# A change to a kernel

A Trainium2 kernel in Tile. Each change is traced through the code before it is run; then its result is given, and at the end why.

## The inputs

From the reference program:

~~~python
D_MODEL = 1024
BATCH = 1
SEQ = 512
DEPTH = 1
CONV_WIDTH = 512
CONV_K = 31
HGRN_HEADS = 4
HGRN_DK = 128
HGRN_DV = 128
HGRN_KW = HGRN_HEADS * HGRN_DK
HGRN_VW = HGRN_HEADS * HGRN_DV
CHUNK = 64
MEM_LEN = 256
XA_HEADS = 4
XA_HEAD_DIM = D_MODEL // XA_HEADS
N_GROUPS = 4
EXPERTS_PER_GROUP = 8
N_EXPERTS = N_GROUPS * EXPERTS_PER_GROUP
TOP_K = 2
D_FF = 512
EPS = 1e-6
ROUTER_BIAS_SCALE = 0.01
_COLS = (CONV_WIDTH, CONV_WIDTH, HGRN_KW, HGRN_KW, HGRN_VW, HGRN_VW, D_MODEL, D_MODEL)
IN_COLS = sum(_COLS)
SPLITS = [sum(_COLS[:i]) for i in range(1, len(_COLS))]
kernel_name = 'hybrid_conv_hgrn2_xattn_hmoe_layer'
_drawn_inputs = setup_inputs
def setup_inputs(seed: int = 0) -> dict:
    key = jax.random.key(seed)
    ks = iter(jax.random.split(key, 32))
    def nrm(shape, fan_in):
        return jax.random.normal(next(ks), shape, jnp.float32) * (fan_in ** -0.5)
    def gain(shape):
        return 1.0 + 0.02 * jax.random.normal(next(ks), shape, jnp.float32)
    def small(shape, scale):
        return scale * jax.random.normal(next(ks), shape, jnp.float32)
    L = DEPTH
    return {
        'x': jax.random.normal(next(ks), (BATCH, SEQ, D_MODEL), jnp.float32),
        'mem': jax.random.normal(next(ks), (BATCH, MEM_LEN, D_MODEL), jnp.float32),
        'norm_mix_g': gain((L, D_MODEL)),
        'w_in': nrm((L, D_MODEL, IN_COLS), D_MODEL),
        'conv_w': nrm((L, CONV_K, CONV_WIDTH), CONV_K),
        'conv_b': small((L, CONV_WIDTH), 0.02),
        'conv_ln_g': gain((L, CONV_WIDTH)),
        'conv_ln_b': small((L, CONV_WIDTH), 0.02),
        'conv_w_out': nrm((L, CONV_WIDTH, D_MODEL), CONV_WIDTH),
        'hgrn_lb_logits': small((L + 1, HGRN_KW), 0.5),
        'hgrn_onorm_g': gain((L, HGRN_DV)),
        'hgrn_w_out': nrm((L, HGRN_VW, D_MODEL), HGRN_VW),
        'w_mix_out': nrm((L, D_MODEL, D_MODEL), D_MODEL),
        'norm_xa_g': gain((L, D_MODEL)),
        'norm_mem_g': gain((L, D_MODEL)),
        'xa_w_q': nrm((L, D_MODEL, D_MODEL), D_MODEL),
        'xa_w_k': nrm((L, D_MODEL, D_MODEL), D_MODEL),
        'xa_w_v': nrm((L, D_MODEL, D_MODEL), D_MODEL),
        'xa_w_o': nrm((L, D_MODEL, D_MODEL), D_MODEL),
        'norm_ffn_g': gain((L, D_MODEL)),
        'router_group_w': nrm((L, D_MODEL, N_GROUPS), D_MODEL),
        'router_group_b': small((L, N_GROUPS), ROUTER_BIAS_SCALE),
        'router_expert_w': nrm((L, D_MODEL, N_EXPERTS), D_MODEL),
        'router_expert_b': small((L, N_EXPERTS), ROUTER_BIAS_SCALE),
        'moe_w_gate': nrm((L, N_EXPERTS, D_MODEL, D_FF), D_MODEL),
        'moe_w_up': nrm((L, N_EXPERTS, D_MODEL, D_FF), D_MODEL),
        'moe_w_down': nrm((L, N_EXPERTS, D_FF, D_MODEL), D_FF),
        'final_norm_g': gain((D_MODEL,)),
    }
def setup_inputs(seed=0):
    import zlib
    import numpy as np
    out = dict(_drawn_inputs(seed))
    spreads = {}
    factors = {'norm_mix_g': 3.029,
     'conv_b': 2.827,
     'conv_ln_g': 12.345,
     'conv_ln_b': 14.28,
     'hgrn_onorm_g': 5.244,
     'norm_xa_g': 8.0,
     'norm_mem_g': 4.897,
     'router_group_b': 44.264,
     'router_expert_b': 38.504,
     'final_norm_g': 9.73,
     'norm_ffn_g': 8.0}
    for name, (base, spread) in spreads.items():
        noise = np.random.default_rng([zlib.crc32(name.encode()), seed]).standard_normal(out[name].shape)
        drawn = base * np.exp(spread * noise) if base else spread * noise
        out[name] = jnp.asarray(drawn.astype(out[name].dtype))
    for name, factor in factors.items():
        out[name] = (out[name] * factor).astype(out[name].dtype)
    return out
~~~

## The kernel

This version passes the check below. Parts that the changes do not touch are left out, as marked.

~~~python
from contextlib import ExitStack
import numpy as np
import concourse.bacc as bacc
import concourse.bass as bass
import concourse.tile as tile
from concourse import bass_utils, mybir
from concourse._compat import with_exitstack
from concourse.bass import ds
F32 = mybir.dt.float32
F32R = mybir.dt.float32r
BF16 = mybir.dt.bfloat16
I32 = mybir.dt.int32
U8 = mybir.dt.uint8
AF = mybir.ActivationFunctionType
OP = mybir.AluOpType
# ... lines 16 to 18 left out
EPS = 1e-6
BIG = 1e30
T = 512
D = 1024
NB = 4
# ... lines 24 to 27 left out
NE = 32
FF = 512
LEVELS = (64, 32, 16, 8, 4, 2, 1)
NST = 4
# ... lines 32 to 46 left out
def free_size(ap):
    return int(np.prod(ap.shape[1:]))
# ... lines 49 to 54 left out
def pe_cost(out, kw):
    n = free_size(out)
    if kw.get("lhsT") is not None and kw["lhsT"].dtype == F32R:
        return 0.42 * n if n >= 256 else 213
    return 1.68 * n if kw.get("lhsT") is not None else 110
@with_exitstack
def tile_layer(ctx, tc, x, mem, norm_mix_g, w_in, conv_w, conv_b, conv_ln_g, conv_ln_b, conv_w_out,
# ... lines 62 to 68 left out
    V, S, G, PE = meters
# ... lines 70 to 73 left out
    w_in, conv_w, conv_w_out = w_in[0], conv_w[0], conv_w_out[0]
    hgrn_w_out, w_mix_out = hgrn_w_out[0], w_mix_out[0]
    xa_w_q, xa_w_k, xa_w_v, xa_w_o = xa_w_q[0], xa_w_k[0], xa_w_v[0], xa_w_o[0]
    moe_w_gate, moe_w_up, moe_w_down = moe_w_gate[0], moe_w_up[0], moe_w_down[0]
    const = ctx.enter_context(tc.tile_pool(name="const", bufs=1))
    keep = ctx.enter_context(tc.tile_pool(name="keep", bufs=1))
    pool = ctx.enter_context(tc.tile_pool(name="pool", bufs=3))
    psum = ctx.enter_context(tc.tile_pool(name="psum", bufs=8, space=PSUM))
    ctx.enter_context(tc.manual_schedule())
    def unit(name, dt=F32):
# ... lines 84 to 91 stand in the diff
    def plan_t(w, c0, ncols, nk):
        for c in range(c0, c0 + ncols, 256):
            for k in range(0, nk, 4):
                plan.append((w, k, 4, c, 256))
    def plan_n(w, c0, ncols):
        for c in range(c0, c0 + ncols, 512):
            for k in range(0, 8, 2):
                plan.append((w, k, 2, c, 512))
    raws, splits, used = [], [], [0]
    RAW, SPL, WIDE = 4, 3, 16
    extra = []
    def push_raw():
        i = len(raws)
        w, k, nk, c, n = plan[i]
        if i < WIDE:
            if i % 2 == 0:
                raws.append(unit("raw2"))
            else:
                raws.append(raws[i - 1])
# ... lines 111 to 116 left out
        raw = pool.tile([128, 1024], F32, name="raw", tag="raw", bufs=2)
        nc.sync.dma_start(out=raw.rearrange("p (k c) -> p k c", k=nk),
                          in_=w[k * 128:(k + nk) * 128, c:c + n].rearrange("(k p) c -> p k c", p=128))
        raws.append(raw)
    def push_split(lo_eng=None):
# ... lines 122 to 125 left out
        hi, lo = q4("wh", F32R, "wh"), q4("wl", F32R, "wl")
        raw = raws[i][:, i % 2 * 1024:][:, :1024] if i < WIDE else raws[i]
        S.copy(out=hi, in_=raw)
        (lo_eng or (V if i < WIDE and i % 2 else G)).tensor_tensor(out=lo, in0=raw, in1=hi.bitcast(F32), op=OP.subtract)
        splits.append(tuple(t.rearrange("p (k c) -> p k c", k=nk) for t in (hi, lo)))
# ... lines 131 to 154 left out
    def step(t):
        try:
            t[1] = next(t[0]) or 0
# ... lines 158 to 162 left out
        while threads if t is None else t in threads:
            step(t or threads[0])
    def start_thread(gen):
        t = [gen, 0]
        threads.append(t)
# ... lines 168 to 171 left out
    def mm3(ps, a, b, start, stop):
        if len(b[0].shape) == 3:
            ps = ps.rearrange("p (b t) -> p b t", t=128)
        PE.matmul(ps, lhsT=a[0], rhs=b[0], start=start, stop=False)
        PE.matmul(ps, lhsT=a[0], rhs=b[1], start=False, stop=False)
        PE.matmul(ps, lhsT=a[1], rhs=b[0], start=False, stop=stop)
    def gemm_t(ncols, nk, act, n, evac, parts=1, mid=None):
        for c in range(0, ncols, 256):
            pss = [bank("pt") for _ in range(2)]
            ws = []
            for kh in range(nk // 4):
                ws.append(chunk(SPL if parts == 1 else 2))
                for f in range(2):
                    if parts == 1:
                        for kk in range(4):
                            k = kh * 4 + kk
                            mm3(pss[f][:, :n], [t[:, kk, f * 128:(f + 1) * 128] for t in ws[kh]], act(k),
# ... lines 189 to 194 left out
            if parts > 1:
                m = n // parts
                for q in range(parts):
                    for f in range(2):
                        for k in range(nk):
                            mm3(pss[f][:, q * m:(q + 1) * m],
                                [t[:, k % 4, f * 128:(f + 1) * 128] for t in ws[k // 4]],
# ... lines 202 to 206 left out
    def gemm_n(act, blocks, evac, stagger=False, mid=None, after={}):
        pss = [bank("pn") for _ in range(blocks)]
# ... lines 209 to 213 left out
        for j in range(2 if stagger else 4):
            w = chunk()
            for b in range(blocks):
# ... lines 217 to 220 left out
            if j in after:
                after[j]()
        if stagger:
            ws = [chunk(2), chunk(2)]
            for b in range(blocks):
                for j in range(2):
                    part(2 + j, ws[j], b)
                    if j == 0 and b == blocks - 1:
# ... lines 229 to 232 left out
                if b == blocks - 1:
                    ahead(used[0])
    plan_t(xa_w_k, 0, D, 8)
    plan_n(xa_w_v, 0, D)
# ... lines 237 to 243 left out
    plan_t(w_in, 6 * 512, 2 * D, 8)
    plan_t(hgrn_w_out, 0, D, 4)
    plan_t(conv_w_out, 0, D, 4)
    plan_n(w_mix_out, 0, D)
    plan_t(xa_w_q, 0, D, 8)
    plan_n(xa_w_o, 0, D)
    xs = keep.tile([128, NB, D], F32, name="xs")
    memx = unit("memx").rearrange("p (b d) -> p b d", b=2)
    grow = q4("grow")
# ... lines 253 to 255 left out
    for _ in range(2):
        push_raw()
    gmix = q4("gmix")
    extra.append(lambda: nc.sync.dma_start(out=gmix, in_=norm_mix_g.to_broadcast([128, D])))
    for b in range(NB):
        extra.append(lambda b=b: nc.sync.dma_start(out=xs[:, b, :], in_=x[b * 128:(b + 1) * 128, :]))
# ... lines 262 to 274 left out
    ident = const.tile([128, 128], F32, name="ident")
    G.affine_select(ident, ones, pattern=[[1, 128]], compare_op=OP.is_equal, fill=0.0, base=0,
                    channel_multiplier=-1)
    identr = const.tile([128, 128], F32R, name="identr")
    V.tensor_copy(out=identr, in_=ident)
    onesr = const.tile([128, 128], F32R, name="onesr")
    V.tensor_copy(out=onesr, in_=ones)
    st = const.tile([128, 96], F32, name="st")
    def rsqrt_steps(v, y, t):
        V.tensor_scalar(y.bitcast(I32), v.bitcast(I32), 1, None, op0=OP.arith_shift_right)
        yield
        V.tensor_scalar(y.bitcast(I32), y.bitcast(I32), -1.0, float(0x5F3759DF), op0=OP.mult, op1=OP.add)
        yield
        for _ in range(3):
            V.scalar_tensor_tensor(t, y, -0.5, v, op0=OP.mult, op1=OP.mult)
            yield
            V.tensor_tensor(out=t, in0=t, in1=y, op=OP.mult)
            yield
            V.scalar_tensor_tensor(y, t, 1.5, y, op0=OP.add, op1=OP.mult)
            yield
    def rsqrt(ssq, y, t, n):
        V.tensor_scalar(ssq, ssq, 1.0 / n, EPS, op0=OP.mult, op1=OP.add)
        for _ in rsqrt_steps(ssq, y, t):
            pass
    def rsqrt_col(v, y, t, p):
        V.tensor_scalar(y.bitcast(I32), v.bitcast(I32), 1, None, op0=OP.arith_shift_right)
        yield
        V.tensor_scalar(y.bitcast(I32), y.bitcast(I32), -1.0, float(0x5F3759DF), op0=OP.mult, op1=OP.add)
        yield
        V.scalar_tensor_tensor(t, y, v, y, op0=OP.mult, op1=OP.mult)
        yield
        V.tensor_scalar(t, t, -0.5, 1.5, op0=OP.mult, op1=OP.add)
        yield
        V.tensor_tensor(out=y, in0=y, in1=t, op=OP.mult)
        yield
        V.scalar_tensor_tensor(t, y, v, y, op0=OP.mult, op1=OP.mult)
        yield
        V.tensor_scalar(p, t, 0.375, -1.25, op0=OP.mult, op1=OP.add)
        yield
        V.tensor_scalar(p, p, t, 1.875, op0=OP.mult, op1=OP.add)
        yield
        V.tensor_tensor(out=y, in0=y, in1=p, op=OP.mult)
        yield
# ... lines 318 to 325 left out
        ps = bank("px")
# ... lines 327 to 329 left out
        S.copy(out=dst_h, in_=pv)
        V.tensor_tensor(out=dst_l, in0=pv, in1=dst_h.bitcast(F32), op=OP.subtract)
# ... lines 332 to 335 left out
    V.tensor_copy(out=gmem, in_=pg[:, :8])
    sq = [q4("sq") for _ in range(2)]
# ... lines 338 to 354 left out
    vec_at, at, small = {}, 0, []
# ... lines 356 to 390 left out
    def prepare():
        yield from until("x")
        yield 20000
        for b in range(NB):
            sq = q4("sq")
# ... lines 396 to 398 left out
        for b in range(NB):
# ... lines 400 to 402 left out
            for k2 in range(2):
                sl = slice(b * 128, (b + 1) * 128)
# ... lines 405 to 409 left out
        V.tensor_copy(out=vecs, in_=pv[:, :32])
        V.tensor_scalar(taps, pv[:, 128:128 + TAPS * 4], 0.5, None, op0=OP.mult)
        lbe = tmp[:, 384:400]
        V.tensor_tensor(out=lbe[:, 8:12], in0=vec("lb0", 0, 4), in1=vec("lb1", 0, 4), op=OP.max)
        V.tensor_tensor(out=lbe[:, 0:4], in0=vec("lb0", 0, 4), in1=lbe[:, 8:12], op=OP.subtract)
        V.tensor_tensor(out=lbe[:, 4:8], in0=vec("lb1", 0, 4), in1=lbe[:, 8:12], op=OP.subtract)
        S.activation(lbe[:, 0:8], lbe[:, 0:8], AF.Exp)
        V.tensor_tensor(out=lbe[:, 12:16], in0=lbe[:, 0:4], in1=lbe[:, 4:8], op=OP.add)
# ... lines 418 to 425 left out
        G.iota(prow, pattern=[[1, 128]], base=0, channel_multiplier=0)
        G.iota(pcol, pattern=[[0, 128]], base=0, channel_multiplier=1)
        xr = tmp[:, 768:896].bitcast(I32)
        V.tensor_tensor(out=xr, in0=pcol, in1=prow, op=OP.bitwise_xor)
        V.tensor_tensor(out=trib, in0=prow, in1=pcol, op=OP.is_ge)
        caus, half = tmp[:, 896:1024], tmp[:, 1024:1152]
        V.tensor_tensor(out=caus, in0=prow, in1=pcol, op=OP.is_gt)
# ... lines 433 to 436 left out
        V.tensor_copy(out=masks[:, 7, :], in_=ident)
# ... lines 438 to 447 left out
        G.iota(it1, pattern=[[1, 128]], base=1, channel_multiplier=0, allow_small_or_imprecise_dtypes=True)
        G.iota(dn, pattern=[[-1, 4]], base=4, channel_multiplier=0, allow_small_or_imprecise_dtypes=True)
        V.tensor_scalar(dn, dn, BIG, None, op0=OP.mult)
        G.iota(e_row, pattern=[[1, 32]], base=0, channel_multiplier=0, allow_small_or_imprecise_dtypes=True)
        G.iota(e_col, pattern=[[0, 1]], base=0, channel_multiplier=1)
# ... lines 453 to 456 left out
        V.tensor_copy(out=kc[:, 0:1], in_=kc[:, 6:7].bitcast(I32))
        V.tensor_scalar(kc[:, 2:3], kc[:, 0:1], -1.0, 32.0, op0=OP.mult, op1=OP.add)
        V.tensor_scalar(kc[:, 3:4], kc[:, 0:1], -1e6, 1e6 * NST, op0=OP.mult, op1=OP.add)
        V.tensor_tensor(out=kc[:, 2:3], in0=kc[:, 2:3], in1=kc[:, 3:4], op=OP.max)
        V.memset(R2, 0.0)
        V.tensor_tensor(out=wr, in0=wr, in1=vec("ffn", 0, 8)[:, :, None].to_broadcast([128, 8, 36]), op=OP.mult)
# ... lines 463 to 475 left out
        V.tensor_tensor(out=keyT[:, i, :], in0=ps, in1=rmem, op=OP.mult)
# ... lines 477 to 502 left out
    def hgrn_state():
# ... lines 504 to 507 left out
        sq = q4("sq")
        for b in range(NB):
            po = bank("po")
            for h in range(NH):
                sl = slice(h * 128, (h + 1) * 128)
# ... lines 513 to 516 left out
            if b < NB - 1:
# ... lines 518 to 524 left out
                for h in range(NH):
                    sl = slice(h * 128, (h + 1) * 128)
# ... lines 527 to 535 left out
            for h in range(NH):
                S.activation(sq[:, :128], oN[:, b, h * 128:(h + 1) * 128], AF.Square,
                             accum_out=ssq[:, b * 4 + h:b * 4 + h + 1])
            yield now()
        rsqrt(ssq, y, t, 4 * 128)
        V.tensor_scalar(y, y, 0.5, None, op0=OP.mult)
# ... lines 542 to 552 left out
            V.scalar_tensor_tensor(gT[:, h, :], ps, vec("on", 0), gT[:, h, :], op0=OP.mult, op1=OP.mult)
# ... lines 554 to 611 left out
        V.tensor_tensor(out=kevb, in0=cvb[:, :, 127:128].to_broadcast([128, 16, 128]), in1=cvb, op=OP.subtract)
        S.activation(ke, ke, AF.Exp)
        yield from scores(6, prev, prev, at)
        V.tensor_copy(out=elast, in_=qe.rearrange("p c (n t) -> p (c n) t", t=128)[:, :, 127])
        V.tensor_tensor(out=qe, in0=qe, in1=qT, op=OP.mult)
        yield
        V.tensor_tensor(out=ke, in0=ke, in1=kT, op=OP.mult)
# ... lines 619 to 625 left out
        ps = bank(name)
# ... lines 627 to 630 left out
    def conv():
# ... lines 632 to 654 left out
        S.activation(mu, pmu, AF.Copy, scale=1.0 / CW)
        sq = u4("sq")
# ... lines 657 to 668 left out
        V.tensor_copy(out=v, in_=pvar)
        yield
        V.tensor_scalar(v, v, 1.0 / CW, EPS, op0=OP.mult, op1=OP.add)
        V.tensor_scalar(y.bitcast(I32), v.bitcast(I32), 1, None, op0=OP.arith_shift_right)
        V.tensor_scalar(y.bitcast(I32), y.bitcast(I32), -1.0, float(0x5F3759DF), op0=OP.mult, op1=OP.add)
        yield
        for _ in range(3):
# ... lines 676 to 679 left out
        for c in range(6):
            if c < 4:
                V.tensor_tensor(out=cv[:, c, :], in0=cv[:, c, :], in1=y, op=OP.mult)
                V.tensor_scalar(cv[:, c, :], cv[:, c, :], hv[:, c:c + 1], hv[:, 4 + c:5 + c], op0=OP.mult, op1=OP.add)
                S.activation(sq[:, c, :], cv[:, c, :], AF.Tanh)
            if 0 < c < 5:
                V.scalar_tensor_tensor(cv[:, c - 1, :], sq[:, c - 1, :], 1.0, cv[:, c - 1, :], op0=OP.add, op1=OP.mult)
# ... lines 687 to 692 left out
    for c in range(2):
        def ev_cg(i, ps):
            S.activation(uT[:, 2 * c + i, :], ps, AF.Tanh, scale=0.5)
# ... lines 696 to 706 left out
    def ev_gate(i, ps):
# ... lines 708 to 710 left out
        S.activation(gates[w][i // 4][:, i % 4, :], ps, AF.Tanh, scale=0.5)
    gemm_t(2 * D, 8, act_h, T, ev_gate)
# ... lines 713 to 715 left out
        V.scalar_tensor_tensor(t, t, 1.0, ps, op0=OP.add, op1=OP.mult)
    gemm_t(D, 4, lambda k: (ohl[0][:, k, :], ohl[1][:, k, :]), T, ev_rec)
    drain()
    mT = act_pair("m")
    def ev_conv(i, ps):
        t0, t1 = (gates[w][i // 4][:, i % 4, :] for w in range(2))
        V.scalar_tensor_tensor(t0, t0, 1.0, ps, op0=OP.add, op1=OP.mult)
        V.tensor_tensor(out=t0, in0=t0, in1=t1, op=OP.add)
        h, l = (mT[j][i // 4][:, i % 4, :] for j in range(2))
        S.copy(out=h, in_=t0)
        G.tensor_tensor(out=l, in0=t0, in1=h.bitcast(F32), op=OP.subtract)
    gemm_t(D, 4, lambda k: (chl[0][:, k, :], chl[1][:, k, :]), T, ev_conv)
    gxa = q4("gxa")
    nc.sync.dma_start(out=gxa, in_=norm_xa_g.to_broadcast([128, D]))
    h2T = [[unit("h2", F32R).rearrange("p (b k t) -> p b k t", b=4, k=4) for _ in range(2)] for _ in range(2)]
    def resid(b, c, ps, half, col):
        t = xs[:, b, c * 512:(c + 1) * 512]
        V.scalar_tensor_tensor(t, ps, half, t, op0=OP.mult, op1=OP.add)
        sq = q4("sq")
        S.activation(sq[:, :512], t, AF.Square, accum_out=st[:, col + 4 * c + b:col + 4 * c + b + 1])
    xg = [unit("xg").rearrange("p (b d) -> p b d", b=NB) for _ in range(2)]
# ... lines 737 to 741 left out
    def h2_first():
        for b in range(NB):
            gained(b, 0, G)
        yield now() + 5000
        for b in range(NB):
            h2_piece(b, 0)
            yield now()
    gemm_n(taker(mT), NB, lambda b, ps: resid(b, 0, ps, 0.5, 64))
# ... lines 750 to 756 left out
    def split_kv(h):
        t = unit("kv", F32R).rearrange("p (i two m) -> p i two m", i=4, two=2)
# ... lines 759 to 763 left out
    gemm_n(taker(mT), NB, ev_mix, stagger=True)
    drain()
    dump("x1", xs)
    rq, nrq = st[:, 80:84], st[:, 84:88]
    def rest_of_h2():
        h2_piece(3, 1)
        V.tensor_tensor(out=st[:, 64:68], in0=st[:, 64:68], in1=st[:, 68:72], op=OP.add)
        rsqrt(st[:, 64:68], rq, st[:, 72:76], D)
        V.tensor_scalar(nrq, rq, -1.0 / 16.0, None, op0=OP.mult)
        V.tensor_scalar(rq, rq, 1.0 / 16.0, None, op0=OP.mult)
    mx, sm = st[:, 0:16], st[:, 16:32]
# ... lines 775 to 778 left out
    def scores(h, q2):
        Ps = q4("P").rearrange("p (b m) -> p b m", b=4)
        for b2 in range(2):
            ps = bank("psc")
# ... lines 783 to 791 left out
            for j in range(2):
                b = b2 * 2 + j
                S.activation(Ps[:, b, :], pv3[:, j, :], AF.Exp, scale=rq[:, b:b + 1],
                             bias=mx[:, a + j:a + j + 1], accum_out=sm[:, a + j:a + j + 1])
        V.reciprocal(sm[:, h * 4:h * 4 + 4], sm[:, h * 4:h * 4 + 4])
        V.tensor_tensor(out=Ps, in0=Ps,
                        in1=sm[:, h * 4:h * 4 + 4, None].to_broadcast([128, 4, 256]), op=OP.mult)
        return Ps
    def probs_t(h, Ps):
        PT[h] = unit("PT", F32R).rearrange("p (i c t) -> p i c t", i=2, c=2)
        for mc in range(2):
            ps = bank("ppt")
            for b in range(NB):
                PE.transpose(ps[:, b * 128:(b + 1) * 128], Ps[:, b, mc * 128:(mc + 1) * 128], ident)
            S.copy(out=PT[h][:, 0, mc, :], in_=ps)
            V.tensor_tensor(out=PT[h][:, 1, mc, :], in0=ps, in1=PT[h][:, 0, mc, :].bitcast(F32), op=OP.subtract)
    def pv_out(h):
        for k in range(2):
            i = h * 2 + k
            ps = bank("pot")
# ... lines 812 to 818 left out
    for h in range(NH):
        q2 = [q4("q2", F32R).rearrange("p (k t) -> p k t", k=2) for _ in range(2)]
# ... lines 821 to 829 left out
        Ps[h] = scores(h, q2)
        if h < NH - 1:
            split_kv(h + 1)
        if h > 0:
            pv_out(h - 1)
    eviews = [w.rearrange("e (p k) c -> e p (k c)", k=k) for w, k in ((moe_w_gate, 8), (moe_w_up, 8), (moe_w_down, 4))]
    heavy = [[(NE - 1 - i, 32), (NST + i, 96)] for i in range(HEAVY)]
    mids = [*range(2, NST), *range(NST + HEAVY, NST + HEAVY + MIDS)]
    light = list(range(NST + HEAVY + MIDS, NE - HEAVY))
    triple = [[(mids[i], 64), (light[2 * i], 32), (light[2 * i + 1], 32)] for i in range(len(light) // 2)]
# ... lines 840 to 846 stand in the diff
        res, s0 = [], 0
        for j, (o, cap) in enumerate(blocks[p]):
            off = 0
            while off < cap:
                n = 32 if s0 % 64 or cap - off < 64 else 64
                res.append((s0, n, j, off))
                s0, off = s0 + n, off + n
        return res
    def slots(p):
        return sum(cap for o, cap in blocks[p])
    eidx = [None] * NE
    loaded = {}
    def load_unit(src, i, name):
        u = unit(name)
        n = 2048 if nload[0] < 6 * NE - 1 else 1024
        for c in range(0, 2048, n):
            nc.sync.dma_start(out=u[:, c:c + n], in_=src[:, i * 2048 + c:i * 2048 + c + n])
        return u
    def load_halves(src, i, name):
# ... lines 866 to 872 stand in the diff
    def rows_of(u, kk, n):
# ... lines 874 to 881 stand in the diff
        for p, blk in enumerate(blocks):
            for w in range(3):
                loaded[p, w] = [[] for _ in blk]
        for p, blk in enumerate(blocks):
            order = [(p, w, i, j) for w in range(3) for i in range(2) for j in range(len(blk))]
            if p == 0:
                late = order.pop()
            if p == 1:
                g0, g1, u0, u1, d0, d1 = order[0::3]
                order = [*EARLY[:2], d0, late, g0, d1, EARLY[2], g1, u0, u1, EARLY[3], *order[1::3], *order[2::3]]
            for q, w, i, j in order:
                if p > 1 and (q, w, i, j) in EARLY:
                    continue
                o = blocks[q][j][0]
# ... lines 896 to 902 stand in the diff
        14: ("wh", "wl"), 15: ("x", "raw"), 18: ("wh", "wl"), 19: ("wh", "wl"), 20: ("o", "o")}
    def load_ahead(n):
        while nload[0] < min(n, 6 * NE):
            next(loads)
            nload[0] += 1
    hb0 = unit("hb").rearrange("p (k t) -> p k t", k=4)
    G.memset(hb0[:, 0, 0:1], 0.0)
    for i in range(2, 12, 2):
        extra.append(lambda i=i: load_ahead(i))
    gemm_n(taker(oT), NB, lambda b, ps: resid(b, 0, ps, 1.0, 32),
           after={0: lambda: probs_t(3, Ps[3]), 1: lambda: pv_out(3)})
    plT, pl = bank("plT"), bank("pl")
    rtmp = q4("rtmp")
    rat = [0]
    def rt(*shape):
        n = int(np.prod(shape))
# ... lines 919 to 921 left out
        if len(shape) == 2:
            a = a.rearrange("p (a b) -> p a b", a=shape[0])
# ... lines 924 to 926 left out
    def x2_t(b, half):
        ps = bank("px")
        for k in range(4):
            PE.transpose(ps[:, k * 128:(k + 1) * 128], xs[:, b, (half * 4 + k) * 128:(half * 4 + k + 1) * 128], ident)
        return ps
    def half0():
        for b in range(NB):
# ... lines 934 to 936 left out
        for k in range(4):
            PE.matmul(plT[:36, :], lhsT=wr[:, k, :], rhs=hb0[:, k, :], start=k == 0, stop=False, skip_group_check=True)
    def turned(b):
        ps = x2_t(b, 1)
        hb1[b] = q4("hb1")
        S.copy(out=hb1[b][:, 0:512], in_=ps)
    def logits(b):
        sl = slice(b * 128, (b + 1) * 128)
        for k in range(4):
            PE.matmul(plT[:36, sl], lhsT=wr[:, 4 + k, :], rhs=hb1[b][:, k * 128:(k + 1) * 128], start=False,
                      stop=k == 3, skip_group_check=True)
        S.copy(out=hb1[b][:36, 512:640], in_=plT[:36, sl])
    def logits_back(b):
        PE.transpose(pl[:, b * 36:(b + 1) * 36], hb1[b][:36, 512:640], ident[:36, :36])
    def factor(b):
        v, y, t, p = (st[:, c + b:c + b + 1] for c in (32, 36, 40, 44))
        V.scalar_tensor_tensor(v, y, 1.0 / D, v, op0=OP.mult, op1=OP.add)
        yield
        yield from rsqrt_col(v, y, t, p)
# ... lines 956 to 960 left out
    def route(b):
# ... lines 962 to 964 left out
        V.scalar_tensor_tensor(lg[:, b, :], pl[:, b * 36:(b + 1) * 36], st[:, 36 + b:37 + b], br,
                               op0=OP.mult, op1=OP.add)
        yield
        V.tensor_reduce(out=col(gm), in_=gl[:, b], axis=AX.X, op=OP.max)
# ... lines 969 to 971 left out
        V.tensor_reduce(out=col(kg), in_=gsel[:, b], axis=AX.X, op=OP.max)
# ... lines 973 to 977 left out
        V.max(out=top[:, b], in_=em[:, b])
        yield
        V.tensor_scalar(eq[:, b], em[:, b], v1, None, op0=OP.is_equal)
        V.tensor_scalar(col(quota), v1, v0, 1.0, op0=OP.is_equal, op1=OP.add)
# ... lines 982 to 988 left out
    def go_on(gens, n=99):
        for _ in range(n):
            for g in gens:
                next(g, None)
    def ev_o(b, ps):
        if b == 0:
            V.tensor_scalar(st[:, 32:36], st[:, 32:36], 1.0 / D, EPS, op0=OP.mult, op1=OP.add)
        if b == 3:
            go_on(ch[0:1], 1)
# ... lines 998 to 1000 left out
        if b == 1:
            go_on(ch[0:2], 10)
        if b == 2:
            go_on(ch[0:1], 4)
    def mid_o(b):
# ... lines 1006 to 1009 left out
        if b > 1:
            logits_back(b - 2)
            go_on(ch[0:1] if b == 2 else ch[1:3], 6)
    ppos = bank("ppos")
# ... lines 1014 to 1018 left out
        V.tensor_tensor(out=PC[:, b, 0:32], in0=ppos[:, b * 32:(b + 1) * 32], in1=Mb[:, b], op=OP.mult)
        yield
    OHB = pool.tile([128, 1024], F32, name="OH", tag="raw", bufs=2).rearrange("p (i b s) -> p i b s", i=2, b=4)
    def one_hot(p, pc):
        OH = OHt[p] = OHB[:, p % 2]
        s0 = 0
        for o, n in blocks[p]:
            V.tensor_tensor(out=OH[:, :, s0:s0 + n], in0=it1[:, None, :n].to_broadcast([128, 4, n]),
                            in1=pc[:, :, o:o + 1].to_broadcast([128, 4, n]), op=OP.is_equal)
            s0 += n
        if s0 < 128:
            V.memset(OH[:, :, s0:], 0.0)
    def xt_rows(XT, ps, k):
        V.tensor_tensor(out=XT[:, k:k + 4, :], in0=ps.rearrange("p (k s) -> p k s", k=4),
                        in1=gfn[:, k:k + 4, None].to_broadcast([128, 4, 128]), op=OP.mult)
    def xt_tile():
        return side("XT").rearrange("p (k s) -> p k s", k=8)
    def gather(OH):
        XT = xt_tile()
        for k in range(8):
            if k % 4 == 0:
                ps = bank("pd")
            sl = slice(k % 4 * 128, k % 4 * 128 + 128)
            for b in range(NB):
                PE.matmul(ps[:, sl], lhsT=xs[:, b, k::8], rhs=OH[:, b, :],
                          start=b == 0, stop=b == NB - 1)
            if k % 4 == 3:
                xt_rows(XT, ps, k - 3)
        return XT
    OHt, XTt = {0: OHB[:, 0]}, {0: xt_tile()}
    g0 = [bank("pd") for _ in range(2)]
    def gather0(b):
        V.tensor_tensor(out=OHt[0][:, b].rearrange("p (j s) -> p j s", j=2),
                        in0=it1[:, None, :64].to_broadcast([128, 2, 64]),
                        in1=PC[:, b, 0:2, None].to_broadcast([128, 2, 64]), op=OP.is_equal)
        yield
        for k in range(8):
            PE.matmul(g0[k // 4][:, k % 4 * 128:k % 4 * 128 + 128], lhsT=xs[:, b, k::8],
                      rhs=OHt[0][:, b, :], start=b == 0 and k % 4 == 0, stop=b == NB - 1, skip_group_check=True)
            if b == NB - 1 and k % 4 == 3:
# ... lines 1059 to 1061 left out
    def chain(b):
        yield from factor(b)
        yield from route(b)
        yield from positions(b)
        yield from gather0(b)
    ch = [chain(b) for b in range(NB)]
    start_thread(half0())
    gemm_n(taker(oT), NB, ev_o, stagger=True, mid=mid_o)
    turned(3)
    logits_back(2)
    go_on(ch[0:3], 2)
    go_on(ch[1:3], 2)
    go_on(ch[0:1], 1)
    go_on(ch[1:2], 1)
    logits(3)
    go_on(ch[2:4], 2)
    go_on(ch[1:4], 2)
    logits_back(3)
    go_on(ch[0:4], 1)
    go_on(ch[2:4], 4)
    go_on(ch[2:4], 1)
    go_on(ch[2:3], 1)
    go_on(ch[1:2])
    go_on(ch[3:4], 3)
    go_on(ch[2:4], 2)
    go_on(ch[2:3], 1)
    go_on(ch[3:4], 6)
    go_on(ch[2:4])
    load_ahead(21)
    dump("x2", xs)
    if upto < 2:
        for b in range(NB):
            nc.sync.dma_start(out=out[b * 128:(b + 1) * 128, :], in_=xs[:, b, :])
        return
    for b in range(NB):
        PE.matmul(ppos[:, 128:160], lhsT=onesb, rhs=Mb[:, b, :], start=b == 0, stop=b == NB - 1)
    pcnt = bank("pcnt")
    for b in range(NB):
        for j in range(2):
            PE.matmul(pcnt[j * 32:(j + 1) * 32, :1], lhsT=Mb[:, b, :], rhs=onesb[:, :1], start=b == 0, stop=b == NB - 1)
    def order():
# ... lines 1103 to 1106 left out
        V.tensor_scalar(krk, krow, kc[:, 1:2], 0.0, op0=OP.is_gt, op1=OP.add, accum_out=kc[:, 4:5])
        for j in range(2):
            sl = slice(j * 32, (j + 1) * 32)
            V.tensor_scalar(R2[sl, sl], e_row[sl, :], kc[sl, 4:5], None, op0=OP.is_equal)
        V.tensor_copy(out=kc[:, 5:6], in_=pcnt[:64, :1])
    def combine_weights():
        ex, c0 = rt(4), rt(4)
        V.tensor_tensor(out=gex, in0=gl, in1=gm[:, :, None].to_broadcast([128, 4, 4]), op=OP.subtract)
        V.tensor_tensor(out=em, in0=em, in1=top[:, :, 0:1].to_broadcast([128, 4, 32]), op=OP.subtract)
        V.tensor_scalar(em, em, -1000.0, None, op0=OP.max)
        V.tensor_tensor(out=ex, in0=top[:, :, 1], in1=top[:, :, 0], op=OP.subtract)
# ... lines 1118 to 1120 left out
        V.tensor_reduce(out=gs, in_=gex, axis=AX.X, op=OP.add)
        V.scalar_tensor_tensor(c0, ex, 1.0, gs, op0=OP.add, op1=OP.mult)
        V.reciprocal(c0, c0)
        V.tensor_tensor(out=em, in0=em, in1=Mb, op=OP.mult)
        V.tensor_tensor(out=PC[:, :, 32:64], in0=em, in1=c0[:, :, None].to_broadcast([128, 4, 32]), op=OP.mult)
    def ordered_ids():
        pid = bank("pid")
# ... lines 1128 to 1131 left out
    def ordered():
        pct = bank("pct")
        for b in range(NB):
            PE.transpose(pct[:64, b * 128:(b + 1) * 128], PC[:, b, :], ident)
        pcs = q4("pcs")
        S.copy(out=pcs[:64, :512], in_=pct[:64, :])
        ppc = bank("ppc")
        for b in range(NB):
            PE.matmul(ppc[:, b * 64:(b + 1) * 64], lhsT=pcs[:64, b * 128:(b + 1) * 128], rhs=R2, start=True, stop=True)
        V.tensor_copy(out=PCo, in_=ppc[:, :256].rearrange("p (b e) -> p b e", b=4))
    def past_caps():
        t = q4("ext")[0:1, :]
# ... lines 1144 to 1146 left out
        V.memset(capr[:, NST:NST + HEAVY], 96.0)
        V.memset(capr[:, NST + HEAVY + MIDS:], 32.0)
# ... lines 1149 to 1160 left out
        V.tensor_reduce(out=to, in_=dv, axis=AX.X, op=OP.add)
        V.tensor_scalar(to, to, float(NE - 1), None, op0=OP.min)
        V.tensor_tensor(out=dv, in0=dv, in1=nex[:, None, :].to_broadcast([1, NTL, 32]), op=OP.mult)
        V.tensor_reduce(out=tb, in_=dv, axis=AX.X, op=OP.add)
        V.tensor_tensor(out=tb, in0=jt, in1=tb, op=OP.subtract)
        V.tensor_scalar(tb, tb, 128.0, None, op0=OP.mult)
        V.tensor_tensor(out=dv, in0=to[:, :, None].to_broadcast([1, NTL, 32]),
                        in1=e_row[0:1, None, :].to_broadcast([1, NTL, 32]), op=OP.is_equal)
        V.tensor_tensor(out=dv, in0=dv, in1=capr[:, None, :].to_broadcast([1, NTL, 32]), op=OP.mult)
        V.tensor_reduce(out=tc_, in_=dv, axis=AX.X, op=OP.add)
# ... lines 1171 to 1178 stand in the diff
        return accs[b]
    def turned_oh(OH):
        ps = bank("pst")
        for b in range(NB):
            PE.transpose(ps[:, b * 128:(b + 1) * 128], OH[:, b, :], ident)
        oht = q4("oht", F32R)[:, :512]
        S.copy(out=oht, in_=ps)
        return oht
    def token_cols(p, n):
        wc = pool.tile([128, 16], F32, name="wc", tag="wc", bufs=2).rearrange("p (b j) -> p b j", b=4)
        for j in range(n):
            o = blocks[p][j][0]
            V.tensor_copy(out=wc[:, :, j:j + 1], in_=PCo[:, :, 32 + o:33 + o])
        V.tensor_copy(out=wc[:, :, n:n + 1], in_=st[:, 36:40, None])
        return wc
    def slot_cols(p, n, wc=None):
        OH = OHt[p]
        if wc is None:
            wc = token_cols(p, n)
        pw = bank("pw")
        for s0 in range(0, slots(p), 64):
            for b in range(NB):
                PE.matmul(pw[s0:s0 + 64, 0:n + 1], lhsT=OH[:, b, s0:s0 + 64], rhs=wc[:, b, 0:n + 1],
                          start=b == 0, stop=b == NB - 1)
        wsl = pool.tile([128, 8], F32, name="wsl", tag="wsl", bufs=6)
        V.tensor_copy(out=wsl[:slots(p), 1:2], in_=pw[:slots(p), n:n + 1])
        RS[p] = wsl[:, 1:2]
        if n:
            for s0, m, j, off in segments(p):
                V.tensor_copy(out=wsl[s0:s0 + m, 0:1], in_=pw[s0:s0 + m, j:j + 1])
            WS[p] = wsl[:, 0:1]
    def proj(p, which, mid=None):
        ws = loaded[p, which]
        XT = XTt[p]
        ps = bank("pg")
        order = [(k, sg) for k in range(8) for sg in segments(p)]
        if p < 2:
            order.sort(key=lambda u: (u[0] // 4, p and -u[1][0], u[1]))
        for i, (k, (s0, n, j, off)) in enumerate(order):
            w = rows_of(ws[j][k // 4], k % 4, 4)
            PE.matmul(ps[s0:s0 + n, :], lhsT=XT[:, k, s0:s0 + n], rhs=w, start=k == 0, stop=k == 7)
# ... lines 1220 to 1222 left out
    def hidden(sg, hd, n=128):
        ph = bank("ph")
        for k in range(4):
            PE.transpose(ph[:, k * n:(k + 1) * n], sg[:n, k::4], ident[:n, :n])
        S.copy(out=hd[:, :4 * n], in_=ph[:, :4 * n])
    def weighted(pys, wsl, n=128):
        yh, yl = q4("yh", F32R, "wh"), q4("yl", F32R, "wl")
        for hf in range(2):
            sl = slice(hf * 512, (hf + 1) * 512)
            S.activation(yh[:n, sl], pys[hf][:n], AF.Copy, scale=wsl[:n])
# ... lines 1233 to 1239 stand in the diff
        segs = segments(p)
        order = [(k, hf, sg) for k in range(4) for hf in range(2) for sg in segs]
# ... lines 1242 to 1252 stand in the diff
                sl = slice(hf * 512, (hf + 1) * 512)
# ... lines 1254 to 1277 stand in the diff
        oht = turned_oh(OH)
        pw = bank("pw")
        for b in range(NB):
# ... lines 1281 to 1292 stand in the diff
        S.activation(sg, proj1(0), AF.Silu, scale=wsl[:, 1:2])
        V.scalar_tensor_tensor(sg, proj1(1), wsl[:, 1:2], sg, op0=OP.mult, op1=OP.mult)
        hidden(sg, hd)
        pys = []
# ... lines 1297 to 1306 stand in the diff
            ps = bank("pgf")
            PE.matmul(ps, lhsT=ident[0:1, 0:1].to_broadcast([1, 128]), rhs=row[:, hf * 512:(hf + 1) * 512],
                      start=True, stop=True)
            S.copy(out=gfin[:, hf * 512:(hf + 1) * 512], in_=ps)
        return gfin
    def known():
        ordered_ids()
        slot_cols(0, 0)
        combine_weights()
        load_ahead(28)
    order()
    for p in range(nblk):
        if p == nblk - 1:
            grow = q4("grow", tag="wl")[0:1, :]
            nc.scalar.dma_start(out=grow, in_=final_norm_g[None, :])
            ntile = nc.values_load(tli[0:1, 2 * NTL:2 * NTL + 1], min_val=0, max_val=NTL)
        if p:
            load_ahead(6 * sum(len(blk) for blk in blocks[:p + 1]) + 16)
        if p and p + 1 < nblk:
            one_hot(p + 1, PCo)
            wc = token_cols(p + 1, len(blocks[p + 1]))
        t = q4("sghd")
        sg, hd = t[:, :512], t[:, 512:]
        n = slots(p)
        pg = proj(p, 0, None if p else known)
        S.activation(sg[:n], pg[:n], AF.Silu, scale=RS[p][:n])
        if p and p + 1 < nblk:
            slot_cols(p + 1, len(blocks[p + 1]), wc)
        if p > 1:
            combine(OHT[p - 1], Y[p - 1])
        if p == nblk - 1:
            OHT[p] = turned_oh(OHt[p])
            gfin = gain_rows(grow)
        pu = proj(p, 1)
        V.scalar_tensor_tensor(sg[:n], pu[:n], RS[p][:n], sg[:n], op0=OP.mult, op1=OP.mult)
        if p == 1:
            combine(OHT[0], Y[0])
        if p:
            if 1 < p < nblk - 1:
                XTt[p + 1] = gather(OHt[p + 1])
# ... lines 1347 to 1353 stand in the diff
                past_caps()
        else:
            ordered()
            hidden(sg, hd, n)
            one_hot(p + 1, PCo)
            OHT[p] = turned_oh(OHt[p])
            slot_cols(p, len(blocks[p]))
            wc = token_cols(p + 1, len(blocks[p + 1]))
# ... lines 1362 to 1402 stand in the diff
          "router_expert_w", "router_expert_b", "moe_w_gate", "moe_w_up", "moe_w_down", "final_norm_g")
def kernel(**inputs):
    nc = bacc.Bacc("TRN2", target_bir_lowering=False, num_devices=1)
    arrays, aps = {}, []
    for name in INPUTS:
        a = np.ascontiguousarray(inputs[name])
        arrays[f"in_{name}_dram"] = a
        aps.append(nc.dram_tensor(f"in_{name}_dram", a.shape, mybir.dt.from_np(a.dtype), kind="ExternalInput").ap())
    o = nc.dram_tensor("out_0_dram", (1, T, D), F32, kind="ExternalOutput").ap()
    with tile.TileContext(nc) as tc:
# ... lines 1413 to 1415 left out
~~~

## The check

Each version is built for the chip and then run in the instruction-level simulator with its race detector on. The run must end, and the outputs must be finite and agree with the reference within bounds. A version can fail by a data race, a semaphore race, a deadlock, NaN or inf, wrong values, a read of memory that it has not written, or a refusal by the build. The simulator fills memory that was never written with NaN and refuses most reads of bytes that still belong to an earlier tile. Tile gives a tile its slot at its first write; tiles of one tag take their slots in the order in which the code first writes them, while other ready work may be reordered; a deadlock over slots is found when the kernel is built. The race detector takes semaphore waits and drains, with what follows from them, as order. Queue order serves between TensorE's matmuls and transposes, except in the row-tile case below; on another engine it does not order a compute instruction's write after an earlier compute instruction's read, whatever the distance. It also counts as data races, when nothing orders them, two engines on one PSUM bank and 32-partition quadrant, reads included; two matmuls from different row tiles of one tiling mode into one bank and quadrant; and two Pool instructions in which different Q7 cores both read or both write the same 16 partitions, the cores being counted from each operand's start partition. A wait on an engine's compute instruction covers its earlier compute instructions. Most reads of SBUF or PSUM bytes last written under another tensor's name are refused, padding included.

## Change 1, to the kernel above

~~~diff
--- before.py
+++ after.py
@@ -84,8 +84,9 @@
         return pool.tile([128, 2048], dt, name=name, tag="u", bufs=16)
     def side(name):
         return pool.tile([128, 1024], F32, name=name, tag="x", bufs=2)
+    BUFS = {"o": 4, "x": 2, "raw": 2, "wh": 3, "wl": 3}
     def q4(name, dt=F32, tag="o"):
-        return pool.tile([128, 1024], dt, name=name, tag=tag, bufs=4 if tag == "o" else 3)
+        return pool.tile([128, 1024], dt, name=name, tag=tag, bufs=BUFS[tag])
     def bank(name):
         return psum.tile([128, 512], F32, name=name, tag="b")
     plan = []
@@ -840,7 +841,7 @@
     rest = [(o, 64) for o in mids[len(triple):]]
     rest = [rest[i:i + 2] for i in range(0, len(rest), 2)]
     t, h, r = (iter(v) for v in (triple, heavy, rest[::-1]))
-    blocks = [[(0, 64), (1, 64)]] + [next({"t": t, "h": h, "r": r}[c]) for c in "tthrhtrhtrhrt"]
+    blocks = [[(0, 64), (1, 64)]] + [next({"t": t, "h": h, "r": r}[c]) for c in "tthrthrhtrhrt"]
     assert sorted(o for blk in blocks for o, cap in blk) == list(range(NE))
     nblk = len(blocks)
     def segments(p):
@@ -866,7 +867,7 @@
         ts = []
         for h in range(2):
             tag = HALVES[nload[0]][h]
-            ts.append(pool.tile([128, 1024], F32, name=name, tag=tag, bufs={"o": 4, "x": 2, "raw": 2}.get(tag, 3)))
+            ts.append(q4(name, tag=tag))
             c = i * 2048 + h * 1024
             nc.sync.dma_start(out=ts[h], in_=src[:, c:c + 1024])
         return ts
@@ -874,8 +875,7 @@
         if isinstance(u, list):
             u, kk, n = u[kk // (n // 2)], kk % (n // 2), n // 2
         return u.rearrange("p (k c) -> p k c", k=n)[:, kk, :]
-    def expert_src(which, o):
-        e = o if o < NST else eidx[o]
+    def expert_src(which, e):
         v = eviews[which]
         return v[e] if isinstance(e, int) else v[ds(e, 1)].rearrange("e p c -> p (e c)")
     def loader():
@@ -896,7 +896,7 @@
                 if o >= NST and eidx[o] is None:
                     eidx[o] = nc.values_load(ids[0:1, o:o + 1], engines=[SP], min_val=0, max_val=NE - 1)
                 load = load_halves if nload[0] in HALVES else load_unit
-                loaded[q, w][j].append(load(expert_src(w, o), i, "w" + "gud"[w]))
+                loaded[q, w][j].append(load(expert_src(w, o if o < NST else eidx[o]), i, "w" + "gud"[w]))
                 yield
     EARLY = [(2, w, i, 0) for w in range(2) for i in range(2)]
     loads, nload, HALVES = loader(), [0], {
@@ -1171,8 +1171,7 @@
         V.tensor_tensor(out=tb, in0=tb, in1=tc_, op=OP.add)
         V.tensor_copy(out=tli[:, 0:2 * NTL], in_=tf[:, NTL:3 * NTL])
         V.tensor_copy(out=tli[:, 2 * NTL:], in_=endx[:, NE - 1:NE])
-    accs = [pool.tile([128, 1024], F32, name="acc", tag=tag, bufs=bufs)
-            for tag, bufs in (("wh", 3), ("wl", 3), ("raw", 2), ("o", 4))]
+    accs = [q4("acc", tag=tag) for tag in ("wh", "wl", "raw", "o")]
     begun = []
     Y, OHT, WS, RS = {}, {}, {}, {}
     def acc(b):
@@ -1233,7 +1232,7 @@
             V.scalar_tensor_tensor(yl[:n, sl], pys[hf][:n], wsl[:n], yh[:n, sl].bitcast(F32),
                                    op0=OP.mult, op1=OP.subtract)
         return yh[:n], yl[:n]
-    def down(p, hd):
+    def down(p, hd, between=None):
         nw = slots(p)
         ws = loaded[p, 2]
         pys = [bank("py") for _ in range(2)]
@@ -1242,11 +1241,13 @@
         if p == nblk - 1:
             order = [u for sg in segs for u in order if u[0] < 2 and u[2] == sg] + \
                 [u for u in order if u[0] > 1 and u[2] == segs[0]] + [u for u in order if u[0] > 1 and u[2] != segs[0]]
-        for k, hf, (s0, n, j, off) in order:
+        for i, (k, hf, (s0, n, j, off)) in enumerate(order):
+            if between and i and i % 4 == 0:
+                between(i // 4)
             w = rows_of(ws[j][k // 2], k % 2, 2)[:, hf * 512:(hf + 1) * 512]
             PE.matmul(pys[hf][s0:s0 + n, :], lhsT=hd[:, k * nw + s0:k * nw + s0 + n], rhs=w, start=k == 0, stop=k == 3)
         return weighted(pys, WS[p], nw)
-    def combine(oht, y, after=None):
+    def combine(oht, y):
         for b in range(NB):
             for hf in range(2):
                 ps = bank("pc")
@@ -1254,24 +1255,23 @@
                 for i in range(2):
                     PE.matmul(ps, lhsT=oht[:y[i].shape[0], b * 128:(b + 1) * 128], rhs=y[i][:, sl], start=i == 0, stop=i == 1)
                 V.tensor_tensor(out=acc(b)[:, sl], in0=ps, in1=acc(b)[:, sl] if begun else xs[:, b, sl], op=OP.add)
-                if after:
-                    after(b, hf)
         begun.append(1)
     def past(ntile):
         with tc.For_i(0, ntile, 1) as j:
             past_block(j)
+            finish({})
     def past_block(j):
         oj = nc.values_load(tli[0:1, ds(j, 1)], engines=[SP, DVE], min_val=0, max_val=NE - 1)
         bj = nc.values_load(tli[0:1, ds(j + NTL, 1)], engines=[DVE], min_val=0, max_val=T)
         ej = nc.values_load(ids[0:1, ds(oj, 1)], engines=[SP], min_val=0, max_val=NE - 1)
-        it6 = side("it6")
+        it6 = q4("it6", tag="raw")
         G.iota(it6[:, :640], pattern=[[1, 640]], base=1, channel_multiplier=0, allow_small_or_imprecise_dtypes=True)
         pj = pool.tile([128, 16], F32, name="pj", tag="wc", bufs=2)
         pjw = pj[:, 4:12].rearrange("p (b j) -> p b j", j=2)
         V.tensor_copy(out=pj[:, 0:4, None], in_=PCo[:, :, ds(oj, 1)])
         V.tensor_copy(out=pjw[:, :, 0:1], in_=PCo[:, :, ds(oj + 32, 1)])
         V.tensor_copy(out=pjw[:, :, 1:2], in_=st[:, 36:40, None])
-        OH = pool.tile([128, 1024], F32, name="OH", tag="raw", bufs=2)[:, :512].rearrange("p (b s) -> p b s", b=4)
+        OH = OHB[:, nblk % 2]
         V.tensor_tensor(out=OH, in0=it6[:, ds(bj, 128)][:, None, :].to_broadcast([128, 4, 128]),
                         in1=pj[:, 0:4, None].to_broadcast([128, 4, 128]), op=OP.is_equal)
         XT = gather(OH)
@@ -1281,12 +1281,11 @@
             PE.matmul(pw[:, :2], lhsT=OH[:, b, :], rhs=pjw[:, b, :], start=b == 0, stop=b == NB - 1)
         wsl = pool.tile([128, 8], F32, name="wsl", tag="wsl", bufs=6)
         V.tensor_copy(out=wsl[:, 0:2], in_=pw[:, :2])
-        ws = [[load_unit(v[ds(ej, 1)].rearrange("e p c -> p (e c)"), i, "w") for i in range(2)] for v in eviews]
+        ws = [[load_unit(expert_src(w, ej), i, "w") for i in range(2)] for w in range(3)]
         def proj1(which):
             ps = bank("pg")
             for k in range(8):
-                w = ws[which][k // 4].rearrange("p (k c) -> p k c", k=4)[:, k % 4, :]
-                PE.matmul(ps, lhsT=XT[:, k, :], rhs=w, start=k == 0, stop=k == 7)
+                PE.matmul(ps, lhsT=XT[:, k, :], rhs=rows_of(ws[which][k // 4], k % 4, 4), start=k == 0, stop=k == 7)
             return ps
         t = q4("sghd")
         sg, hd = t[:, :512], t[:, 512:]
@@ -1297,10 +1296,53 @@
         for hf in range(2):
             ps = bank("py")
             for k in range(4):
-                w = ws[2][k // 2].rearrange("p (k c) -> p k c", k=2)[:, k % 2, hf * 512:(hf + 1) * 512]
+                w = rows_of(ws[2][k // 2], k % 2, 2)[:, hf * 512:(hf + 1) * 512]
                 PE.matmul(ps, lhsT=hd[:, k * 128:(k + 1) * 128], rhs=w, start=k == 0, stop=k == 3)
             pys.append(ps)
         combine(oht, weighted(pys, wsl[:, 0:1]))
+    sums = {}
+    def begin(sums, b, hf):
+        sums[b, hf] = bank("fin")
+        PE.matmul(sums[b, hf], lhsT=ident, rhs=acc(b)[:, hf * 512:(hf + 1) * 512], start=True, stop=False,
+                  skip_group_check=True)
+    def begin_some(i):
+        for b, hf in ((0, 0), (1, 0), (0, 1), (1, 1), (2, 0), (2, 1))[2 * i - 2:2 * i]:
+            begin(sums, b, hf)
+    def final_factor(b):
+        h0, h1, v, y, t, p = (st[:, c + b:c + b + 1] for c in (0, 4, 8, 12, 16, 20))
+        V.scalar_tensor_tensor(v, h0, EPS, h1, op0=OP.add, op1=OP.add)
+        yield
+        yield from rsqrt_col(v, y, t, p)
+    def finish(sums):
+        oht, y = OHT[nblk - 1], Y[nblk - 1]
+        fin = [final_factor(b) for b in range(NB)]
+        rb = [q4("res", tag=tag) for tag in ("o", "o", "x", "x")]
+        def store(b, hf):
+            sl = slice(hf * 512, (hf + 1) * 512)
+            V.scalar_tensor_tensor(rb[b][:, sl], sums[b, hf], st[:, 12 + b:13 + b], gfin[:, sl], op0=OP.mult, op1=OP.mult)
+            nc.sync.dma_start(out=out[b * 128:(b + 1) * 128, sl], in_=rb[b][:, sl])
+        for b in range(NB):
+            for hf in range(2):
+                if (b, hf) not in sums:
+                    begin(sums, b, hf)
+                for i in range(2):
+                    PE.matmul(sums[b, hf], lhsT=oht[:y[i].shape[0], b * 128:(b + 1) * 128],
+                              rhs=y[i][:, hf * 512:(hf + 1) * 512], start=False, stop=i == 1, skip_group_check=True)
+                sq = q4("sq", tag="raw")
+                S.activation(sq[:, :512], sums[b, hf], AF.Square, scale=D ** -0.5,
+                             accum_out=st[:, 4 * hf + b:4 * hf + b + 1])
+        go_on(fin[0:1], 6)
+        go_on(fin[0:2], 4)
+        store(0, 0)
+        go_on(fin[1:2], 2)
+        store(0, 1)
+        go_on(fin[1:3])
+        store(1, 0)
+        store(1, 1)
+        go_on(fin[3:4])
+        for b in (2, 3):
+            store(b, 0)
+            store(b, 1)
     def gain_rows(row):
         gfin = unit("gfin")[:, :D]
         for hf in range(2):
@@ -1347,7 +1389,7 @@
             hidden(sg, hd, n)
             if p < nblk - 1:
                 OHT[p] = turned_oh(OHt[p])
-            Y[p] = down(p, hd)
+            Y[p] = down(p, hd, begin_some if p == nblk - 1 else None)
             if p == 1:
                 XTt[2] = gather(OHt[2])
             if p == 3:
@@ -1362,41 +1404,8 @@
             Y[p] = down(p, hd)
             slot_cols(p + 1, len(blocks[p + 1]), wc)
             XTt[p + 1] = gather(OHt[p + 1])
+    finish(sums)
     past(ntile)
-    res = [unit("res").rearrange("p (b d) -> p b d", b=2) for _ in range(2)]
-    def norm2(b):
-        v, t1, y, t = (st[:, c + b:c + b + 2] for c in (0, 4, 8, 12))
-        V.scalar_tensor_tensor(v, t1, 1.0, v, op0=OP.mult, op1=OP.add)
-        yield
-        V.tensor_scalar(v, v, 1.0 / D, EPS, op0=OP.mult, op1=OP.add)
-        yield
-        yield from rsqrt_steps(v, y, t)
-    fin = [norm2(0), norm2(2)]
-    def store(b):
-        rb, a = res[b // 2][:, b % 2, :], st[:, 8 + b:9 + b]
-        if b == 3:
-            V.scalar_tensor_tensor(rb, acc(b), a, gfin, op0=OP.mult, op1=OP.mult)
-        elif b == 1:
-            V.tensor_scalar(rb, rb, a, None, op0=OP.mult)
-        else:
-            S.activation(rb, rb, AF.Copy, scale=a)
-        nc.sync.dma_start(out=out[b * 128:(b + 1) * 128, :], in_=rb)
-    def last(b, hf):
-        sl = slice(hf * 512, (hf + 1) * 512)
-        t = q4("sq", tag="wl")
-        S.activation(t[:, :512], acc(b)[:, sl], AF.Square, accum_out=st[:, 4 * hf + b:4 * hf + b + 1])
-        if b < 3:
-            G.tensor_tensor(out=res[b // 2][:, b % 2, sl], in0=acc(b)[:, sl], in1=gfin[:, sl], op=OP.mult)
-        if b * 2 + hf >= 5:
-            go_on(fin[0:1], 2 if b == 2 else 1)
-    combine(OHT[nblk - 1], Y[nblk - 1], last)
-    go_on(fin[0:1], 5)
-    go_on(fin, 12)
-    store(0)
-    store(1)
-    go_on(fin)
-    store(2)
-    store(3)
 INPUTS = ("x", "mem", "norm_mix_g", "w_in", "conv_w", "conv_b", "conv_ln_g", "conv_ln_b", "conv_w_out",
           "hgrn_lb_logits", "hgrn_onorm_g", "hgrn_w_out", "w_mix_out", "norm_xa_g", "norm_mem_g",
           "xa_w_q", "xa_w_k", "xa_w_v", "xa_w_o", "norm_ffn_g", "router_group_w", "router_group_b",
~~~

### Trace

1. The diff, hunk by hunk.
 - `q4` takes its slot count from `BUFS`: o 4, x 2, raw 2, wh 3, wl 3.
 - The block string changes order.
 - `load_halves` and `accs` go through `q4`, and `expert_src` takes the expert itself.
 - `down` gains `between`, and `combine` loses `after`.
 - `past` runs `finish({})` in each trip.
 - In `past_block`, `it6` moves from tag x to tag raw, and `OH` becomes a view of `OHB`. The weights go through `expert_src` and `rows_of`.
 - New: `begin`, `begin_some`, `final_factor` and `finish` (PSUM tag b, `st` columns 0 to 23, tags o, x and raw).
 - The last `down` gets `begin_some`. The tail becomes `finish(sums)` followed by `past(ntile)`, and the old `res`, `norm2`, `store` and `last` go.

2. Bufs table. The old `load_halves` used `{"o": 4, "x": 2, "raw": 2}.get(tag, 3)`, and `accs` used wh 3, wl 3, raw 2, o 4. `BUFS` holds the same counts. All of these tiles are `[128, 1024]` F32, so no slot count or size moves.

3. Block order. The old string `tthrhtrhtrhrt` has t 5, h 4, r 4. The new `tthrthrhtrhrt` has t 5, h 4, r 4. The assertion over `range(NE)` still sees every expert once. `nblk` is 14, and the last block is still a `t` with caps 64, 32, 32. `EARLY` names block 2, which stays the second t.

4. `expert_src`. The loader evaluates `o if o < NST else eidx[o]` after `eidx[o]` is loaded, as before. In the loop `ej` is a runtime value, so the `ds(e, 1)` branch is taken, the same expression as the old one. `rows_of(u, k % 4, 4)` on a full unit is the old rearrange.

5. `begin_some` in the last `down`. Block 13 has three segments (64, 32, 32), so `order` has 4 × 2 × 3 = 24 entries. `between` is called at i = 4, 8, 12, 16, 20 with 1 to 5. The slices are `[0:2]`, `[2:4]`, `[4:6]`, then empty. Six `fin` banks and two `py` banks make 8, the size of the pool. Are other banks needed while the six stand? `weighted` needs none. `finish` then asks for (3, 0) and (3, 1), which can take the `py` banks once Y is written. The bank count closes.

6. Values of the sums. `begin` multiplies `ident` by `acc(b)` with `start=True`, and each half owns a whole bank. Block 12's `combine` at p = 13 precedes the last `down`, so `acc` already holds blocks 0 to 12. Two matmuls with `start=False` then add block 13. The interleaved `py` groups lie in other banks, so no `first_mm` there clears these bits; the Trainium skill (PSUM) puts the zero region at one bank by the quadrants written.

7. Statistics. `Square` with `scale=D ** -0.5` gives the sum of x²/D for each half, and `final_factor` forms h0 + EPS + h1. Generator 0 needs ten steps (one, then nine in `rsqrt_col`); `go_on` gives it 6 + 4 = 10 before `store(0, 0)`. Generator 1 gets 4 + 2 and then 99 before `store(1, 0)`. Generator 2 is run out alongside it, and generator 3 before the stores of b = 2 and 3. The arithmetic closes.

8. Tags o and x in `finish`. In o there are `accs[3]`, `OHT[13]` and two `res`: four of four, since `sghd` is last read by the last `down`. In x there are two `res`: two of two, since the last XT is dead after `proj`. Inside `past_block`, o holds `accs[3]`, `OHT[13]`, `sghd` and `oht`: four. These fit.

9. Tags wh and wl in the loop: the accumulator, Y[13] (now read by `finish({})`), and the new `yh` or `yl` make three of three. `grow` in wl is dead after `gain_rows`. These fit.

10. Tag raw has 2 slots. Its users from the MoE on:
 - `OHB = pool.tile(... tag="raw", bufs=2)`, first written in `gather0`;
 - half-load 15, `("x", "raw")`;
 - `accs[2]`, first written by `combine(OHT[0], Y[0])` at p = 1;
 - new: `sq = q4("sq", tag="raw")` in `finish`, and `it6 = q4("it6", tag="raw")` in `past_block`.
 Does load 15 fit the count of two? Block 0 supplies 12 loads less `late`, numbers 0 to 10. Block 1's order follows as E0, E1, d0, late, g0, so number 15 is g0 of block 1. It is read by `proj(1, 0)`, before `accs[2]` is first written after `proj(1, 1)`. So two slots sufficed: `OHB` with the half, then `OHB` with `accs[2]`.

11. Is either holder dead when `sq` is first written in `finish(sums)`? `accs[2]` is read and written later, by `combine` inside `past_block`: `V.tensor_tensor(out=acc(b)[:, sl], ...)`. It is read again by `begin` in `finish({})`. It lives to the end of the loop. Before the change, `OHB` was last used by block 13 (`OHB[:, 1]`), and the loop's `OH` took the slot it left. Now `OH = OHB[:, nblk % 2]`, that is `OHB[:, 0]`. The loop writes it with `is_equal`, and `gather`, the `pw` matmuls and `turned_oh` read it. A tile is released only after all its accessors, so `OHB` also lives through the loop.

12. The first `finish(sums)` therefore needs a third raw slot. `S.activation(sq[:, :512], sums[0, 0], ...)` waits for the release of `OHB` or `accs[2]`. Each release depends on accesses inside `past(ntile)`, which stands after `finish(sums)`. The statistics for `final_factor` come from that activation, and the stores follow from them. Could the loop be scheduled ahead? Its own `it6` is a raw tile written after the first `sq`, and tiles of one tag are first written in code order. `OH` needs `it6` as `in0`, so the last access of `OHB` waits for `it6`, which waits for a slot behind `sq`. The cycle is closed.

13. Would a different runtime `ntile` avoid it? Slots are assigned at build over the traced program, so a trip count of 0 changes nothing. Inside the loop alone the count is also three: `OHB`, `accs[2]` and `it6`.

14. Other places. Engines are legal: ScalarE and VectorE read PSUM in `finish`, and Pool's `iota` writes SBUF. Each `out` half is rewritten by the loop from `rb` on the same queue. Queue order does not order these two DMA writes, so Tile's DRAM tracking would have to; that comes after the slot question.

15. Weighing. Arithmetic, banks, and tags o, x, wh and wl all fit. Tag raw has three overlapping lifetimes in two slots on every schedule, with each release depending on work behind the blocked first write. The forecast is a slot deadlock found at build.

Verdict before the run: it deadlocks (chance of passing: 4 in 100).

### Result

The version deadlocked.

~~~text
DeadlockException: Deadlock detected!
Tile sq_7640 (needed by I-7641, InstActivation from kernel.py::45) is waiting for a slot of tag 'raw' of pool 'pool' (bufs=2); all of that tag's slots are held by OH_4103, acc_4497.
If the tiles on a line above must be live at the same time, raise bufs= for their tag or give some of them another tag.
  line 1421, in kernel: with tile.TileContext(nc) as tc:
~~~

## Trying a fix

Steps 10 to 13 found this fault: `OH_4103` is `OHB`, `acc_4497` is `accs[2]`, and `sq_7640` is the third tile in the two raw slots. `it6` would be next. Tag wl has room for `sq`, tag x for `it6`; both must move.

~~~diff
--- before.py
+++ after.py
@@ -1265,5 +1265,5 @@
         bj = nc.values_load(tli[0:1, ds(j + NTL, 1)], engines=[DVE], min_val=0, max_val=T)
         ej = nc.values_load(ids[0:1, ds(oj, 1)], engines=[SP], min_val=0, max_val=NE - 1)
-        it6 = q4("it6", tag="raw")
+        it6 = side("it6")
         G.iota(it6[:, :640], pattern=[[1, 640]], base=1, channel_multiplier=0, allow_small_or_imprecise_dtypes=True)
         pj = pool.tile([128, 16], F32, name="pj", tag="wc", bufs=2)
@@ -1329,5 +1329,5 @@
                     PE.matmul(sums[b, hf], lhsT=oht[:y[i].shape[0], b * 128:(b + 1) * 128],
                               rhs=y[i][:, hf * 512:(hf + 1) * 512], start=False, stop=i == 1, skip_group_check=True)
-                sq = q4("sq", tag="raw")
+                sq = q4("sq", tag="wl")
                 S.activation(sq[:, :512], sums[b, hf], AF.Square, scale=D ** -0.5,
                              accum_out=st[:, 4 * hf + b:4 * hf + b + 1])
~~~

Raw keeps only `OHB` and `accs[2]`. Tag wl holds its accumulator, block 13's `yl`, and in turn the loop's `yl` or one `sq`: three. Tag x holds `it6` and `XT`, both dead before the two `res` tiles: two. No space is added. The risk is a fault hidden until now, such as the order of the rewritten `out` stores or a left-out long-lived tile; the counts favour a pass. Chance of passing: 82 in 100.

The patched version passed the check.

The patched version passed, which confirms that tag wl has room for `sq` and tag x for `it6`. It was not run on a chip. The patch cures the fault for the check and keeps all of the change but two tags: `it6` is back in tag x, and the new `sq` is in wl, where the old tail had its squares. It gives up little: the eight `sq` tiles of each `finish` take turns in the one wl slot that the accumulator and block 13's `yl` leave. The two edits were not run separately.

## Why change 1 failed

The case turns on the two holders' last uses, which are in the loop, behind `finish(sums)`. The loop's work on them waits for `it6`, a raw tile first written after `sq`, so it cannot free a slot for `sq`. Before the change the loop's fresh `OH` took the slot that `OHB` left after the last block, `it6` was in tag x, and the squares of the old tail were in wl.

On a chip. The build stops while the instructions are being ordered, so no program exists and nothing reaches a chip.

The trace in hindsight. The forecast was right. Step 12 decided it: it names `sq`, both holders, and the loop accesses that keep them. Step 10's count holds on recount: loads 0 to 10 for block 0, then 11, 12, d0 13, late 14, g0 15. The six begun sums plus two `py` make 8 banks, and ten generator steps are needed before `store(0, 0)`. Step 13's claim about `it6` is not shown by the message, which stops at `sq`, and no run moved `sq` alone. The patched version keeps the `fin` banks, the generator counts, the rewritten `out` halves and the `res` tiles in o and x, so the checker accepts all of these, the fit in step 8 included. The trip count `ntile` of the run is not printed, so the pass does not show that the loop's body, with its second writes to `out`, was executed; the slots are settled at build either way. The slot that step 9 counts for the loop's `yl` also serves `sq`, in turn.

To carry over. When a change gives a long-lived tile a later use, in a loop or not, instead of allocating a fresh one, recount its tag's slots over the extended lifetime, including every tile of that tag first written before that last use.
